# A change to a kernel

A Trainium2 kernel in Tile. Each change is traced through the code before it is run; then its result is given, and at the end why.

## The inputs

From the reference program:

~~~python
D_MODEL = 2048
BATCH = 1
SEQ = 512
DEPTH = 1
CTX_LEN = 256
GRID_W = 64
MIX_WIDTH = D_MODEL
MLSTM_HEAD_DIM = 128
MLSTM_HEADS = (MIX_WIDTH // 2) // MLSTM_HEAD_DIM
MLSTM_WIDTH = MLSTM_HEADS * MLSTM_HEAD_DIM
MLSTM_CHUNK = 128
DIFF_V_DIM = 128
DIFF_QK_DIM = DIFF_V_DIM // 2
DIFF_HEADS = (MIX_WIDTH - MLSTM_WIDTH) // DIFF_V_DIM
DIFF_WIDTH = DIFF_HEADS * DIFF_V_DIM
ROPE_FREQS = DIFF_QK_DIM // 4
ROPE_BASE = 10000.0
Q_BLOCK = 128
D_FF = 5632
CONV_W = 3
N_MOD = 6
EPS = 1e-6
OFF_MQ = 0
OFF_MK = MLSTM_WIDTH
OFF_MV = 2 * MLSTM_WIDTH
OFF_MO = 3 * MLSTM_WIDTH
OFF_MG = 4 * MLSTM_WIDTH
OFF_DQ = OFF_MG + 4 * MLSTM_HEADS
OFF_DK = OFF_DQ + DIFF_HEADS * 2 * DIFF_QK_DIM
OFF_DV = OFF_DK + DIFF_HEADS * 2 * DIFF_QK_DIM
IN_COLS = OFF_DV + DIFF_WIDTH
kernel_name = "hybrid_mlstm_diffattn_convffn_dit_block"
~~~

The reference program's inputs, by name, type and shape:

~~~text
x: float32 [1, 512, 2048]
c: float32 [1, 2048]
ctx: float32 [1, 256, 2048]
c_ctx: float32 [2048]
w_mod: float32 [1, 2048, 12288]
b_mod: float32 [1, 12288]
g_pre_mix: float32 [1, 2048]
g_post_mix: float32 [1, 2048]
w_in: float32 [1, 2048, 7200]
b_gate: float32 [1, 4, 8]
conv_qk_w: float32 [1, 3, 2048]
conv_qk_b: float32 [1, 2048]
g_mlstm: float32 [1, 1024]
lambda_q1: float32 [1, 64]
lambda_k1: float32 [1, 64]
lambda_q2: float32 [1, 64]
lambda_k2: float32 [1, 64]
g_diff: float32 [1, 128]
w_out: float32 [1, 2048, 2048]
g_pre_ffn: float32 [1, 2048]
g_post_ffn: float32 [1, 2048]
w_up: float32 [1, 2048, 11264]
conv_ffn_w: float32 [1, 3, 11264]
conv_ffn_b: float32 [1, 11264]
w_down: float32 [1, 5632, 2048]
~~~

## The kernel

This version passes the check below. Parts that the changes do not touch are left out, as marked.

~~~python
from contextlib import ExitStack
import concourse.bass as bass
import concourse.tile as tile
from concourse import mybir
F32 = mybir.dt.float32
F32R = mybir.dt.float32r
AF = mybir.ActivationFunctionType
ALU = mybir.AluOpType
AX = mybir.AxisListType
PSUM = bass.MemoryType.PSUM
DRAM = bass.MemoryType.DRAM
P = 128
D = 2048
KT = 16
TL = 512
TC = 256
TA = TL + TC
NH = 8
DFF = 5632
NFF = DFF // P
EPS = 1e-6
LAM_INIT = 0.8 - 0.6
QS = 64 ** -0.5
KS = 128 ** -0.5
MQ, MK, MV, MO, DQ, DK, DV = 0, 8, 16, 24, 32, 40, 48
MG = 56
# ... lines 27 to 33 stand in the diff
    for n, w in layout:
        out[n] = (off, off + w)
# ... lines 36 to 42 stand in the diff
    ("ident", 128), ("mf", 128), ("mb", 128), ("ones", 128), ("sel", 2),
])
class Prog:
    def __init__(self, tc, I, out):
# ... lines 47 to 66 stand in the diff
    def mm3(self, ps, whi, wlo, ahi, alo, start, stop):
        mm = self.nc.tensor.matmul
        mm(ps, whi, ahi, start=start, stop=False)
        mm(ps, whi, alo, start=False, stop=False)
        mm(ps, wlo, ahi, start=False, stop=stop)
    def setup(self, ctx):
# ... lines 73 to 80 stand in the diff
        self.ps_mm = e(tc.tile_pool(name="ps_mm", bufs=2, space=PSUM))
        self.ps_cx = e(tc.tile_pool(name="ps_cx", bufs=1, space=PSUM))
        self.ps_big = e(tc.tile_pool(name="ps_big", bufs=1, space=PSUM))
        self.ps_sm = e(tc.tile_pool(name="ps_sm", bufs=3, space=PSUM))
        self.dram = e(tc.tile_pool(name="scr", bufs=1, space=DRAM))
        self.cols = self.p_c.tile([P, NCOLS], F32, name="cols")
        self.tabs = self.p_c.tile([P, NTABS], F32, name="tabs")
        nc.sync.dma_start(self.cols, I["cols"])
        nc.sync.dma_start(self.tabs, I["tabs"])
        self.ident = self.T("ident")
        self.ones = self.T("ones")
        self.mhalf = self.p_c.tile([P, 8], F32, name="mhalf")
        nc.vector.memset(self.mhalf, -0.5)
    def C(self, n):
        a, b = COLS[n]
        return self.cols[:, a:b]
    def T(self, n):
        a, b = TABS[n]
        return self.tabs[:, a:b]
    def rstd(self, dst, ss, n, scale):
        nc = self.nc
        nc.vector.tensor_scalar(dst, ss, scale, EPS, ALU.mult, ALU.add)
# ... lines 103 to 114 stand in the diff
        pss = self.ps_sm.tile([P, 512], F32, tag="sm", name=name + "_ss")
        for j in range(n):
# ... lines 117 to 142 stand in the diff
        nc.tensor.matmul(pc[:, 2:4], res[:, 128:256], self.T("sel"), start=True, stop=True)
        a = self.C("bA")
        nc.vector.tensor_scalar(self.modc[:, kt, 0:2], pc[:, 0:2], a[:, 2 * kt:2 * kt + 1], None, ALU.add)
        nc.vector.tensor_scalar(self.modc[:, kt, 2:4], pc[:, 2:4], self.bA1[:, kt:kt + 1],
                                self.C("gpm")[:, kt:kt + 1], ALU.add, ALU.mult)
    def modulate_in(self, kt, which, x, rb, w, hi, lo):
        nc = self.nc
        s = self.modc[:, kt, 2 + which:3 + which]
        sh = self.modc[:, kt, which:which + 1]
        nc.vector.tensor_tensor(x, x, rb[:, :w], ALU.mult)
        nc.scalar.activation(hi, x, AF.Identity, bias=sh, scale=s)
        nc.vector.tensor_scalar(x, x, s, sh, ALU.mult, ALU.add)
        nc.vector.tensor_tensor(lo, x, hi.bitcast(F32), ALU.subtract)
    def modb_steps(self):
        nc, I = self.nc, self.I
        for q in range(4):
            for cc in range(4):
                acc = self.slot("macc")
                for kg in range(4):
                    raw = self.p_raw.tile([P, 2048], F32, tag="raw", name="raw")
                    nc.sync.dma_start(raw, I["wmB"][q, cc, kg])
                    for j in range(4):
                        kc = kg * 4 + j
                        c = self.csil[:, kc, 0:1]
                        r = raw[:, j * 512:(j + 1) * 512]
                        if kc == 0:
                            nc.vector.tensor_scalar(acc, r, c, None, ALU.mult)
# ... lines 170 to 206 stand in the diff
        nc.vector.memset(self.csil, 0.0)
        nc.vector.scalar_tensor_tensor(th, th, 1.0, c2, ALU.add, ALU.mult)
        nc.vector.tensor_scalar(self.csil[:, :, 0:2], th, 0.5, None, ALU.mult)
        nc.vector.tensor_scalar(self.bA1, self.C("bA").rearrange("p (k j) -> p k j", j=2)[:, :, 1], 1.0, None, ALU.add)
        lam = self.C("lam").rearrange("p (a b) -> p a b", b=64)
        lt = self.p_s.tile([P, 2, 64], F32, tag="lt", name="lt")
        l2 = self.p_s.tile([P, 2], F32, tag="l2", name="l2")
        nc.vector.tensor_tensor(lt, lam[:, 0::2, :], lam[:, 1::2, :], ALU.mult)
        nc.vector.reduce_sum(l2, lt, axis=AX.X)
# ... lines 216 to 251 stand in the diff
            nc.sync.dma_start(t.rearrange("p (k t) -> p k t", k=2), I["cT"][k // 2])
            cxs += [t[:, :TC], t[:, TC:]]
        rbc = self.rms_bcast(cxs, TC, "rc")
        self.chl = []
        for kt in range(KT):
# ... lines 257 to 298 stand in the diff
        pa = self.p_at1
        self.cos = self.slot("cos")
        self.sin = self.slot("sin")
        nc.gpsimd.dma_start(self.cos, self.I["rope"][0])
        nc.gpsimd.dma_start(self.sin, self.I["rope"][1])
        self.cw = pa.tile([P, 16, 4], F32, name="cw")
        c = self.C("cqk").rearrange("p (a b) -> p a b", b=4)
        nc.vector.tensor_scalar(self.cw[:, 0:8, :], c[:, 0:8, :], 0.5, None, ALU.mult)
        nc.vector.tensor_scalar(self.cw[:, 8:16, :], c[:, 8:16, :], 0.5 * KS, None, ALU.mult)
        self.gml = pa.tile([P, 8], F32, name="gml")
        nc.vector.tensor_scalar(self.gml, self.C("gml"), 0.5, None, ALU.mult)
        self.gdf = pa.tile([P, 1], F32, name="gdf")
        nc.vector.tensor_scalar(self.gdf, self.C("gdf"), 1.0 - LAM_INIT, None, ALU.mult)
    def gates(self, psl, psc):
        nc = self.nc
        R = 40
        bg = self.C("bg")
        pg = self.p_s
        if True:
            def g(name):
                return self.p_a3.tile([R, TA], F32, tag="a3", name=name)
# ... lines 320 to 348 left out
            ml = pg.tile([R, 6], F32, name="g_ml")
# ... lines 350 to 377 left out
                ps = self.ps_sm.tile([P, 512], F32, tag="sm", name="gt")
# ... lines 379 to 393 left out
        nc.scalar.activation(dst, src, AF.Identity, bias=w[:, 3:4], scale=w[:, 1:2])
        nc.vector.scalar_tensor_tensor(dst[:, 1:n], src[:, 0:n - 1], w[:, 0:1], dst[:, 1:n], ALU.mult, ALU.add)
        nc.vector.scalar_tensor_tensor(dst[:, 0:n - 1], src[:, 1:n], w[:, 2:3], dst[:, 0:n - 1], ALU.mult, ALU.add)
    def mlstm_qko(self, h):
        nc = self.nc
        q = self.slot("q")
        self.conv3(q, self.acc.pop(MQ + h), self.cw[:, h, :], TL)
        th = self.slot("qth")
        nc.scalar.activation(th, q, AF.Tanh)
        nc.vector.scalar_tensor_tensor(q, th, 1.0, q, ALU.add, ALU.mult)
        self.q = q
        to = self.acc.pop(MO + h)
        nc.scalar.activation(to, to, AF.Tanh, scale=0.5)
        nc.vector.tensor_scalar(to, to, 1.0, self.gml[:, h:h + 1], ALU.add, ALU.mult)
        self.to = to
        self.mrow, self.wrow = [], []
        for d in range(2):
            for i, lst in ((0, self.mrow), (1, self.wrow)):
                t = self.slot("row")
                nc.gpsimd.dma_start(t, self.row_d[i, d, h:h + 1, :].broadcast_to([P, TL]))
                lst.append(t)
    def mlstm_k(self, h, psl, psc):
        nc = self.nc
        k = self.p_a3.tile([P, 774], F32, tag="a3", name="k")
        th = self.p_a3.tile([P, 774], F32, tag="a3", name="kth")
        w = self.cw[:, 8 + h, :]
        self.conv3(k[:, 0:TC], psc, w, TC)
        self.conv3(k[:, TC:TA], psl, w, TL)
        nc.scalar.activation(th[:, :TA], k[:, :TA], AF.Tanh, scale=1.0 / KS)
        nc.vector.scalar_tensor_tensor(k[:, :TA], th[:, :TA], 1.0, k[:, :TA], ALU.add, ALU.mult)
        self.k = k
        ps = self.ps_big.tile([P, 1024], F32, tag="big", name="kt")
        for j in range(6):
            nc.tensor.transpose(ps[:, j * P:(j + 1) * P], k[:, j * P:(j + 1) * P], self.ident)
        self.kw = []
        for d in range(2):
            t = self.p_a3.tile([P, 774], F32, tag="a3", name="kw")
            r = 32 * d + h
            tv = t[:, :TA].rearrange("p (c d) -> p c d", d=P)
            pv = ps[:, :TA].rearrange("p (c d) -> p c d", d=P)
            for (a, b, s) in (((0, 5, 0),) if d == 0 else ((0, 2, 4), (3, 6, 1))):
                nc.vector.tensor_tensor(tv[:, a:b, :], pv[:, a:b, :],
                                        self.wscol[:, s:s + b - a, r:r + 1].broadcast_to([P, b - a, P]), ALU.mult)
            self.kw.append(tv)
    def v_nat(self, psl, psc, w):
        nc = self.nc
        vt = self.p_a3.tile([P, 774], F32, tag="a3", name="vt")
        nc.scalar.copy(vt[:, 0:TC], psc)
        nc.scalar.copy(vt[:, TC:TA], psl)
        ps = self.ps_big.tile([P, 1024], F32, tag="big", name="vtp")
        for j in range(6):
            nc.tensor.transpose(ps[:, j * P:(j + 1) * P], vt[:, j * P:(j + 1) * P], self.ident)
        v = self.p_a3.tile([P, 6, 129], F32, tag="a3", name="v")
# ... lines 447 to 450 left out
    def mlstm_v(self, h, psl, psc):
        self.v = self.v_nat(psl, psc, 129)
    def mlstm_rest(self, h):
        nc = self.nc
        q, k, v = self.q, self.k, self.v
        C = []
        for d in range(2):
            kw = self.kw[d]
            c = self.p_cst.tile([P, 4, 129], F32, tag="cst", name="cst")
            order = (2, 3, 4, 5) if d == 0 else (5, 4, 3, 2)
            ps = self.ps_sm.tile([P, 512], F32, tag="sm", name="st")
# ... lines 462 to 464 left out
            for i in range(3):
                blk = order[i]
                col = blk if d == 0 else blk - 2
                ps = self.ps_sm.tile([P, 512], F32, tag="sm", name="st")
                nc.tensor.matmul(ps[:, :129], kw[:, blk, :], v[:, blk, :], start=True, stop=True)
                nc.vector.scalar_tensor_tensor(c[:, i + 1, :], c[:, i, :], self.dec[:, d, h, col:col + 1],
                                               ps[:, :129], ALU.mult, ALU.add)
            C.append(c)
        pss = self.ps_sm.tile([P, 512], F32, tag="sm", name="s")
        for j in range(4):
            nc.tensor.matmul(pss[:, j * P:(j + 1) * P], k[:, TC + j * P:TC + (j + 1) * P], q[:, j * P:(j + 1) * P],
                             start=True, stop=True)
        pw, qw = [], []
        for d in range(2):
            w = self.mrow[d]
            m = self.T("mf") if d == 0 else self.T("mb")
            for j in range(4):
                col = 2 + j if d == 0 else j
                nc.vector.scalar_tensor_tensor(w[:, j * P:(j + 1) * P], self.mrow[d][:, j * P:(j + 1) * P],
                                               self.acol[:, col, 32 * d + h:32 * d + h + 1], m,
                                               ALU.subtract, ALU.max)
            nc.scalar.activation(w, w, AF.Exp, scale=-1.0)
            nc.vector.tensor_tensor(w, pss, w, ALU.mult)
            pw.append(w)
            t = self.wrow[d]
# ... lines 490 to 496 stand in the diff
            js = slice(j * P, (j + 1) * P)
            for d in range(2):
                o = po[:, d * 129:(d + 1) * 129]
                st = j if d == 0 else 3 - j
                nc.tensor.matmul(o, pw[d][:, js], v[:, 2 + j, :], start=True, stop=False)
                nc.tensor.matmul(o, qw[d][:, js], C[d][:, st, :], start=False, stop=True)
            den = self.p_s.tile([P, 2], F32, tag="den", name="den")
            fl = self.p_s.tile([P, 2], F32, tag="fl", name="fl")
            nc.vector.tensor_copy(fl[:, 0:1], self.flcol[:, 2 + j, h:h + 1])
            nc.vector.tensor_copy(fl[:, 1:2], self.flcol[:, j, 32 + h:33 + h])
            pd = po[:, 128:387:129]
            pd = po[:, :258].rearrange("p (a b) -> p a b", b=129)[:, :, 128]
            nc.vector.scalar_tensor_tensor(den, pd, -1.0, fl, ALU.mult, ALU.max)
            nc.vector.tensor_tensor(den, pd, den, ALU.max)
# ... lines 511 to 517 stand in the diff
        pt = self.ps_sm.tile([P, 512], F32, tag="sm", name="ht")
        for j in range(4):
            nc.tensor.transpose(pt[:, j * P:(j + 1) * P], hn[:, j * P:(j + 1) * P], self.ident)
        nc.vector.tensor_tensor(self.to, pt, self.to, ALU.mult)
        self.put_mix(h, self.to)
    def rope(self, dst, src):
        nc = self.nc
        t = self.slot("rot")
        nc.vector.stream_shuffle(t, src, [i ^ 16 for i in range(32)])
        nc.vector.tensor_tensor(t, t, self.sin, ALU.mult)
        nc.vector.tensor_tensor(dst, src, self.cos, ALU.mult)
        nc.vector.tensor_tensor(dst, dst, t, ALU.add)
    def diff_q(self, h):
        a = self.acc.pop(DQ + h)
        self.rope(a, a)
        self.dq = a
    def diff_k(self, h, psl, psc):
        nc = self.nc
        k = self.p_a3.tile([P, 774], F32, tag="a3", name="dk")
        nc.scalar.copy(k[:, 0:TC], psc)
        nc.scalar.copy(k[:, TC:TA], psl)
        self.rope(k[:, TC:TA], k[:, TC:TA])
        self.dk = k
    def diff_v(self, h, psl, psc):
        self.dv = self.v_nat(psl, psc, P)
    def diff_rest(self, h):
# ... lines 544 to 550 stand in the diff
            pr = []
            z = self.p_s.tile([P, 2], F32, tag="z", name="z")
            mx = self.p_s.tile([P, 2], F32, tag="mx", name="mx")
            for c in range(2):
                cs = slice(64 * c, 64 * c + 64)
                ps = self.ps_big.tile([P, 1024], F32, tag="big", name="sc")
                nc.tensor.matmul(ps[:, 0:512], q[cs, ts], k[cs, 0:512], start=True, stop=True)
                nc.tensor.matmul(ps[:, 512:TA], q[cs, ts], k[cs, 512:TA], start=True, stop=True)
                nc.vector.reduce_max(mx[:, c:c + 1], ps[:, :TA], axis=AX.X)
                nc.vector.tensor_scalar(mx[:, c:c + 1], mx[:, c:c + 1], -QS, None, ALU.mult)
                p = self.p_a3.tile([P, 774], F32, tag="a3", name="p")
                nc.scalar.activation(p[:, :TA], ps[:, :TA], AF.Exp, bias=mx[:, c:c + 1], scale=QS, accum_out=z[:, c:c + 1])
                pr.append(p)
            rz = self.p_s.tile([P, 2], F32, tag="rz", name="rz")
            cf = self.p_s.tile([P, 1], F32, tag="cf", name="cf")
            nc.vector.reciprocal(rz, z)
            nc.vector.scalar_tensor_tensor(cf, rz[:, 1:2], z[:, 0:1], self.nlam, ALU.mult, ALU.mult)
            nc.vector.scalar_tensor_tensor(pr[0][:, :TA], pr[1][:, :TA], cf, pr[0][:, :TA], ALU.mult, ALU.add)
            pt = self.ps_big.tile([P, 1024], F32, tag="big", name="pt")
            for j in range(6):
                nc.tensor.transpose(pt[:, j * P:(j + 1) * P], pr[0][:, j * P:(j + 1) * P], self.ident)
            pT = self.p_a3.tile([P, 774], F32, tag="a3", name="pT")
            nc.scalar.copy(pT[:, :TA], pt[:, :TA])
            po = self.ps_sm.tile([P, 512], F32, tag="sm", name="do")
# ... lines 575 to 581 stand in the diff
        pt = self.ps_sm.tile([P, 512], F32, tag="sm", name="ot")
        for j in range(4):
            nc.tensor.transpose(pt[:, j * P:(j + 1) * P], on[:, j * P:(j + 1) * P], self.ident)
        m = self.slot("mixd")
        nc.scalar.activation(m, pt, AF.Copy, scale=self.gdf)
        self.put_mix(8 + h, m)
    def put_mix(self, k, t):
        if k % 8 < 6:
# ... lines 590 to 693 stand in the diff
                nc.scalar.activation(u, u, AF.Silu)
                v = self.up(2 * f + 1)
                nc.vector.tensor_tensor(u, u, v, ALU.mult)
# ... lines 697 to 722 stand in the diff
    import numpy as np
    import concourse.bacc as bacc
    from concourse.bass_utils import run_bass_kernel_spmd
    f32 = np.float32
    A = {k: np.asarray(v) for k, v in inputs.items()}
    con = np.ascontiguousarray
    def colt(v):
        return v.reshape(-1, P).T
    arrays = {}
    x, cx = A["x"][0], A["ctx"][0]
    arrays["xT"] = con(x.T.reshape(KT, P, TL))
    arrays["xn"] = con(x.reshape(4, P, D))
    arrays["cT"] = con(cx.T.reshape(KT // 2, 2, P, TC).transpose(0, 2, 1, 3))
    wm = A["w_mod"][0].reshape(KT, P, 6, KT, P)
    arrays["wmA"] = con(wm[:, :, 0:2].transpose(3, 1, 0, 2, 4)).reshape(KT, P, KT * 256)
    wb = A["w_mod"][0].reshape(4, 4, P, 6, 4, 512)[:, :, :, 2:6]
    arrays["wmB"] = con(wb.transpose(3, 4, 0, 2, 1, 5)).reshape(4, 4, 4, P, 2048)
    wi = A["w_in"][0]
    g0 = 4 * 1024
    wmain = np.concatenate([wi[:, :g0], wi[:, g0 + 32:]], axis=1)
    wt = wmain.reshape(KT, P, 56, P).transpose(2, 1, 0, 3)
    wg = np.zeros((D, P), f32)
    for i, r in enumerate((0, 64, 32, 96)):
        wg[:, r:r + 8] = wi[:, g0 + 8 * i:g0 + 8 * i + 8]
# ... lines 747 to 768 stand in the diff
    put("bg", bg)
    cq = np.concatenate([A["conv_qk_w"][0], A["conv_qk_b"][0][None]], axis=0)
    put("cqk", cq.reshape(4, 16, P).transpose(2, 1, 0))
    put("gml", colt(A["g_mlstm"][0]))
    put("gdf", A["g_diff"][0])
    cf = np.concatenate([A["conv_ffn_w"][0], A["conv_ffn_b"][0][None]], axis=0)
    put("cff", cf.reshape(4, 2, NFF, P).transpose(3, 2, 1, 0))
    lam = np.concatenate([A["lambda_q1"][0], A["lambda_k1"][0], A["lambda_q2"][0], A["lambda_k2"][0]])
    put("lam", np.broadcast_to(lam, (P, 256)))
    arrays["cols"] = cols
    tabs = np.zeros((P, NTABS), f32)
    i = np.arange(P)
    tv = {
        "ident": np.eye(P), "ones": np.ones((P, P)),
        "mf": np.where(i[:, None] <= i[None, :], 0.0, 1e30),
        "mb": np.where(i[:, None] >= i[None, :], 0.0, 1e30),
        "sel": (i[:, None] % 32 == np.arange(2)[None, :]),
# ... lines 786 to 797 left out
    I = {}
    arrays = {f"in_{k}": v for k, v in arrays.items()}
    for k, v in arrays.items():
        I[k[3:]] = nc.dram_tensor(k, v.shape, mybir.dt.from_np(v.dtype), kind="ExternalInput").ap()
# ... lines 802 to 806 left out
~~~

## The check

Each version is built for the chip and then run in the instruction-level simulator with its race detector on. The run must end, and the outputs must be finite and agree with the reference within bounds. A version can fail by a data race, a semaphore race, a deadlock, NaN or inf, wrong values, a read of memory that it has not written, or a refusal by the build. The simulator fills memory that was never written with NaN and refuses most reads of bytes that still belong to an earlier tile. Tile gives a tile its slot at its first write; tiles of one tag take their slots in the order in which the code first writes them, while other ready work may be reordered; a deadlock over slots is found when the kernel is built.

## Change 1, to the kernel above

~~~diff
--- before.py
+++ after.py
@@ -27,7 +27,7 @@
 FIRST = [MQ, MQ + 1, MQ + 2, MQ + 3, MO, MO + 1, MO + 2, MO + 3, DQ, DQ + 1, DQ + 2, DQ + 3]
 KB = 2
 NKB = KT // KB
-CONST_COLS = {}
+MIXG = [[0, 1, 2, 3], [8, 9, 10, 11], [4, 5, 12, 13], [6, 7, 14, 15]]
 def _cols(layout):
     off = 0
     out = {}
@@ -36,7 +36,7 @@
         off += w
     return out, off
 COLS, NCOLS = _cols([
-    ("c2", 32), ("bA", 32), ("bBc", 32), ("gpm", 16), ("gpf", 16),
+    ("c2", 32), ("bA", 32), ("gpm", 16),
     ("bg", 1), ("cqk", 64), ("gml", 8), ("gdf", 1), ("cff", 88 * 4), ("lam", 256),
 ])
 TABS, NTABS = _cols([
@@ -47,20 +47,27 @@
         self.tc, self.nc, self.I, self.out = tc, tc.nc, I, out
     def slot(self, name, dt=F32):
         return self.p_slot.tile([P, 512], dt, tag="slot", name=name)
-    def load_w(self, src, n):
+    def load_w(self, src, n, act=False):
         raw = self.p_raw.tile([P, 2048], F32, tag="raw", name="raw")
         self.nc.sync.dma_start(raw[:, :n], src)
         his, los = [], []
-        for j in range(0, n, 512):
-            hi = self.p_w.tile([P, 512], F32R, tag="whi", name="whi")
-            lo = self.p_w.tile([P, 512], F32R, tag="wlo", name="wlo")
-            self.split(hi, lo, raw[:, j:j + 512])
+        if act:
+            bh, bl = self.act("wact"), self.act("wact")
+        for j in range(n // 512):
+            if act:
+                hi, lo = bh[:, j, :], bl[:, j, :]
+            else:
+                hi = self.p_w.tile([P, 512], F32R, tag="whi", name="whi")
+                lo = self.p_w.tile([P, 512], F32R, tag="wlo", name="wlo")
+            self.split(hi, lo, raw[:, j * 512:(j + 1) * 512])
             his.append(hi)
             los.append(lo)
         def get(o, w):
             p, q = o // 512, o % 512
             return his[p][:, q:q + w], los[p][:, q:q + w]
         return get
+    def act(self, name):
+        return self.p_act.tile([P, 4, 512], F32R, tag="act", name=name)
     def split(self, hi, lo, src):
         self.nc.scalar.copy(hi, src)
         self.nc.vector.tensor_tensor(lo, src, hi.bitcast(F32), ALU.subtract)
@@ -73,8 +80,8 @@
         nc, tc, I = self.nc, self.tc, self.I
         e = ctx.enter_context
         self.p_c = e(tc.tile_pool(name="const", bufs=1))
-        self.p_slot = e(tc.tile_pool(name="slots", bufs=36))
-        self.p_act = e(tc.tile_pool(name="acts", bufs=32))
+        self.p_slot = e(tc.tile_pool(name="slots", bufs=30))
+        self.p_act = e(tc.tile_pool(name="acts", bufs=8))
         self.p_raw = e(tc.tile_pool(name="raw", bufs=2))
         self.p_w = e(tc.tile_pool(name="w", bufs=4))
         self.p_s = e(tc.tile_pool(name="small", bufs=2))
@@ -103,12 +110,14 @@
         nc.gpsimd.tensor_tensor(dst, dst, self.mhalf[:, :n], ALU.pow)
     def rms_bcast(self, xs, w, name):
         nc = self.nc
-        acc = self.slot(name + "_acc")
+        def tmp(n):
+            return self.p_st.tile([P, 512], F32, tag=n, name=name + n, bufs=2 if n in ("rsq", "rrb") else 1)
+        acc = tmp("racc")
         for k in range(KT):
             if k == 0:
                 nc.scalar.activation(acc[:, :w], xs[0], AF.Square)
             else:
-                sq = self.slot(name + "_sq")
+                sq = tmp("rsq")
                 nc.scalar.activation(sq[:, :w], xs[k], AF.Square)
                 nc.vector.tensor_tensor(acc[:, :w], acc[:, :w], sq[:, :w], ALU.add)
         n = w // P
@@ -117,26 +126,26 @@
             nc.tensor.matmul(pss[:, j:j + 1], acc[:, j * P:(j + 1) * P], self.ones[:, 0:1], start=True, stop=True)
         r = self.p_s.tile([P, 4], F32, tag="r4", name=name + "_r")
         self.rstd(r[:, :n], pss[:, :n], n, 1.0 / D)
-        dg = self.slot(name + "_dg")
+        dg = tmp("rdg")
         for j in range(n):
             nc.vector.tensor_scalar(dg[:, j * P:(j + 1) * P], self.ident, r[:, j:j + 1], None, ALU.mult)
         psb = self.ps_sm.tile([P, 512], F32, tag="sm", name=name + "_b")
         nc.tensor.matmul(psb[:, :w], self.ones, dg[:, :w], start=True, stop=True)
-        rb = self.slot(name + "_rb")
+        rb = tmp("rrb")
         nc.scalar.copy(rb[:, :w], psb[:, :w])
         return rb
     def mod_a(self, kt):
         nc, I = self.nc, self.I
         ps = self.ps_big.tile([P, 1024], F32, tag="big", name="mod")
         for half in range(2):
-            raw = self.p_raw.tile([P, 2048], F32, tag="raw", name="raw")
+            raw = self.p_mr.tile([P, 2048], F32, tag="mraw", name="mraw")
             nc.sync.dma_start(raw, I["wmA"][kt, :, half * 2048:(half + 1) * 2048])
             for j in range(8):
                 kc = half * 8 + j
                 q = kc % 4
                 nc.tensor.matmul(ps[32 * q:32 * q + 32, :256], self.csil[:, kc, :], raw[:, j * 256:(j + 1) * 256],
                                  start=kc < 4, stop=kc >= 12, skip_group_check=True, tile_position=(0, 32 * q))
-        res = self.slot("mod_res")
+        res = self.p_st.tile([P, 256], F32, tag="mres", name="mres")
         nc.scalar.copy(res[:, :256], ps[:, :256])
         pc = self.ps_cx.tile([P, 512], F32, tag="cx", name="modc")
         nc.tensor.matmul(pc[:, 0:2], res[:, 0:128], self.T("sel"), start=True, stop=True)
@@ -170,37 +179,25 @@
                         else:
                             nc.vector.scalar_tensor_tensor(acc, r, c, acc, ALU.mult, ALU.add)
                     yield
-                pc = self.ps_cx.tile([P, 512], F32, tag="cx", name="modc2")
-                ks = slice(cc * 4, cc * 4 + 4)
-                if q in (1, 2):
-                    for j in range(4):
-                        nc.tensor.matmul(pc[:, j:j + 1], acc[:, j * P:(j + 1) * P], self.ones[:, 0:1], start=True, stop=True)
-                    b = self.C("bBc")[:, (q - 1) * 16 + cc * 4:(q - 1) * 16 + cc * 4 + 4]
-                    if q == 1:
-                        nc.vector.tensor_tensor(self.sh2[:, ks], pc[:, :4], b, ALU.add)
-                    else:
-                        nc.vector.tensor_tensor(self.s2[:, ks], pc[:, :4], b, ALU.add)
-                        nc.vector.scalar_tensor_tensor(self.s2[:, ks], self.s2[:, ks], 1.0, self.C("gpf")[:, ks], ALU.add, ALU.mult)
-                else:
-                    g = 0 if q == 0 else 1
-                    cs = slice(cc * 512, (cc + 1) * 512)
-                    rb, rg = self.slot("rb"), self.slot("rg")
-                    nc.gpsimd.dma_start(rb[0:1, :], I["rows"][g:g + 1, cs])
-                    nc.gpsimd.dma_start(rg[0:1, :], I["rows"][2 + g:3 + g, cs])
-                    nc.tensor.matmul(pc[0:1, :], self.ones[:, 0:1], acc, start=True, stop=True)
-                    nc.vector.tensor_tensor(rb[0:1, :], pc[0:1, :], rb[0:1, :], ALU.add)
-                    nc.vector.tensor_tensor(rb[0:1, :], rb[0:1, :], rg[0:1, :], ALU.mult)
-                    nc.gpsimd.dma_start(self.gg_d[g:g + 1, cs], rb[0:1, :])
+                pc = self.ps_sm.tile([P, 512], F32, tag="sm", name="modr")
+                cs = slice(cc * 512, (cc + 1) * 512)
+                rb = self.slot("rb")
+                nc.gpsimd.dma_start(rb[0:1, :], I["rows"][q:q + 1, cs])
+                nc.tensor.matmul(pc[0:1, :], self.ones[:, 0:1], acc, start=True, stop=True)
+                nc.vector.tensor_tensor(rb[0:1, :], pc[0:1, :], rb[0:1, :], ALU.add)
+                if q != 1:
+                    rg = self.slot("rg")
+                    nc.gpsimd.dma_start(rg[0:1, :], I["rows"][4 + q:5 + q, cs])
+                    nc.vector.scalar_tensor_tensor(rb[0:1, :], rb[0:1, :], 1.0 if q == 2 else 0.0, rg[0:1, :], ALU.add, ALU.mult)
+                nc.gpsimd.dma_start(self.gg_d[q:q + 1, cs], rb[0:1, :])
     def phase_in(self):
         nc, I = self.nc, self.I
         pc = self.p_c
         self.modc = pc.tile([P, KT, 4], F32, name="modc_sb")
         self.bA1 = pc.tile([P, KT], F32, name="bA1")
         self.csil = pc.tile([P, KT, 32], F32, name="csil")
-        self.sh2 = pc.tile([P, KT], F32, name="sh2")
-        self.s2 = pc.tile([P, KT], F32, name="s2")
         self.nlam = pc.tile([P, 1], F32, name="nlam")
-        self.gg_d = self.dram.tile([2, D], F32, name="gg_d")
+        self.gg_d = self.dram.tile([4, D], F32, name="gg_d")
         c2 = self.C("c2").rearrange("p (k j) -> p k j", j=2)
         th = self.p_s.tile([P, KT, 2], F32, tag="cth", name="cth")
         nc.scalar.activation(th, c2, AF.Tanh, scale=0.5)
@@ -216,36 +213,86 @@
         nc.scalar.activation(l2, l2, AF.Exp)
         nc.vector.tensor_tensor(self.nlam, l2[:, 1:2], l2[:, 0:1], ALU.subtract)
         nc.vector.tensor_scalar(self.nlam, self.nlam, -LAM_INIT, None, ALU.add)
+        self.steps = self.modb_steps()
+        self.mix = [None] * KT
+        self.mix_d = self.dram.tile([KT, P, TL], F32, name="mix_d")
+        self.acc_d = self.dram.tile([48, P, TL], F32, name="acc_d")
+        self.acc = {}
+        with self.tc.tile_pool(name="start", bufs=2) as self.p_st, \
+                self.tc.tile_pool(name="mraw", bufs=3) as self.p_mr:
+            self.startup()
+            for base in (MQ, MO, DQ):
+                self.lat_tile(base + 4)
+            self.spill([b + h for h in (1, 2, 3, 4) for b in (MQ, MO, DQ)])
+            self.context()
+        with self.tc.tile_pool(name="at1", bufs=1) as self.p_at1, \
+                self.tc.tile_pool(name="cst", bufs=2) as self.p_cst, \
+                self.tc.tile_pool(name="a3", bufs=11) as self.p_a3:
+            self.attn_setup()
+            psl, psc = self.proj(MG, True)
+            self.gates(psl, psc)
+            for h in range(NH):
+                for base in (MQ, MO, DQ):
+                    if h >= 5:
+                        self.lat_tile(base + h)
+                    elif h >= 1:
+                        t = self.slot("accr")
+                        nc.gpsimd.dma_start(t, self.acc_d[base + h])
+                        self.acc[base + h] = t
+                self.mlstm_qko(h)
+                self.mlstm_k(h, *self.proj(MK + h, True))
+                self.mlstm_v(h, *self.proj(MV + h, True))
+                self.mlstm_rest(h)
+                self.diff_q(h)
+                self.diff_k(h, *self.proj(DK + h, True))
+                self.diff_v(h, *self.proj(DV + h, True))
+                self.diff_rest(h)
+    def lat_tile(self, m):
+        ps, _ = self.proj(m, False)
+        self.acc[m] = self.slot("acc")
+        self.nc.scalar.copy(self.acc[m], ps)
+    def spill(self, ms):
+        for m in ms:
+            self.nc.gpsimd.dma_start(self.acc_d[m], self.acc.pop(m))
+    def startup(self):
+        nc, I = self.nc, self.I
         xs = []
         for k in range(KT):
             t = self.slot("xT")
             nc.sync.dma_start(t, I["xT"][k])
             xs.append(t)
         rb = self.rms_bcast(xs, TL, "rx")
-        self.lhi, self.llo = [], []
-        acc = {}
+        self.ah = [self.act("lhi") for _ in range(4)]
+        self.al = [self.act("llo") for _ in range(4)]
+        def prep(kt):
+            self.mod_a(kt)
+            hi, lo = self.hl(kt)
+            self.modulate_in(kt, 0, xs[kt], rb, TL, hi, lo)
+        for kt in range(KB):
+            prep(kt)
+        n = 0
         for kb in range(NKB):
-            for kt in range(kb * KB, (kb + 1) * KB):
-                self.mod_a(kt)
-                hi = self.p_act.tile([P, 512], F32R, tag="act", name="lhi")
-                lo = self.p_act.tile([P, 512], F32R, tag="act", name="llo")
-                self.modulate_in(kt, 0, xs[kt], rb, TL, hi, lo)
-                self.lhi.append(hi)
-                self.llo.append(lo)
             for half in range(2):
                 get = self.load_w(I["w0"][kb, half], 1536)
+                if kb + 1 < NKB:
+                    for kt in range((kb + 1) * KB + half * KB // 2, (kb + 1) * KB + (half + 1) * KB // 2):
+                        prep(kt)
                 for j in range(6):
                     m = FIRST[half * 6 + j]
-                    ps = self.ps_mm.tile([P, 512], F32, tag="mm", name="mm")
+                    n += 1
+                    if n % 5 < 2:
+                        ps = self.ps_mm.tile([P, 512], F32, tag="mm", name="mm0")
+                    else:
+                        ps = self.ps_sm.tile([P, 512], F32, tag="sm", name="mm0")
                     for k2 in range(KB):
-                        kt = kb * KB + k2
-                        self.mm3(ps, *get((j * KB + k2) * P, P), self.lhi[kt], self.llo[kt], k2 == 0, k2 == KB - 1)
+                        self.mm3(ps, *get((j * KB + k2) * P, P), *self.hl(kb * KB + k2), k2 == 0, k2 == KB - 1)
                     if kb == 0:
-                        acc[m] = self.slot("acc")
-                        nc.scalar.copy(acc[m], ps)
+                        self.acc[m] = self.slot("acc")
+                        nc.scalar.copy(self.acc[m], ps)
                     else:
-                        nc.vector.tensor_tensor(acc[m], ps, acc[m], ALU.add)
-        self.acc = acc
+                        nc.vector.tensor_tensor(self.acc[m], ps, self.acc[m], ALU.add)
+    def context(self):
+        nc, I = self.nc, self.I
         cxs = []
         for k in range(0, KT, 2):
             t = self.slot("cT")
@@ -257,42 +304,22 @@
             t = self.slot("chl", F32R)
             self.modulate_in(kt, 1, cxs[kt], rbc, TC, t[:, :TC], t[:, TC:])
             self.chl.append(t)
-        self.steps = self.modb_steps()
-        self.mix = [None] * KT
-        self.mix_d = self.dram.tile([KT, P, TL], F32, name="mix_d")
-        self.attn_setup()
-        psl, psc = self.proj(MG, True)
-        self.gates(psl, psc)
-        for h in range(NH):
-            if h >= 4:
-                for base in (MQ, MO, DQ):
-                    psl, _ = self.proj(base + h, False)
-                    acc[base + h] = self.slot("acc")
-                    nc.scalar.copy(acc[base + h], psl)
-            self.mlstm_qko(h)
-            self.mlstm_k(h, *self.proj(MK + h, True))
-            self.mlstm_v(h, *self.proj(MV + h, True))
-            self.mlstm_rest(h)
-            self.diff_q(h)
-            self.diff_k(h, *self.proj(DK + h, True))
-            self.diff_v(h, *self.proj(DV + h, True))
-            self.diff_rest(h)
-        for _ in self.steps:
-            pass
+    def hl(self, kt):
+        return self.ah[kt // 4][:, kt % 4, :], self.al[kt // 4][:, kt % 4, :]
     def proj(self, m, with_ctx):
         get = self.load_w(self.I["w1"][m], 2048)
         psl = self.ps_mm.tile([P, 512], F32, tag="mm", name="mm")
-        for kt in range(KT):
-            self.mm3(psl, *get(kt * P, P), self.lhi[kt], self.llo[kt], kt == 0, kt == KT - 1)
         psc = None
         if with_ctx:
-            psc = self.ps_cx.tile([P, 512], F32, tag="cx", name="cx")
-            for kt in range(KT):
-                c = self.chl[kt]
-                self.mm3(psc[:, :TC], *get(kt * P, P), c[:, :TC], c[:, TC:], kt == 0, kt == KT - 1)
-            psc = psc[:, :TC]
-        for _ in range(2):
-            next(self.steps, None)
+            psc = self.ps_cx.tile([P, 512], F32, tag="cx", name="cx")[:, :TC]
+        for g in range(4):
+            for kt in range(4 * g, 4 * g + 4):
+                self.mm3(psl, *get(kt * P, P), *self.hl(kt), kt == 0, kt == KT - 1)
+            if with_ctx:
+                for kt in range(4 * g, 4 * g + 4):
+                    c = self.chl[kt]
+                    self.mm3(psc, *get(kt * P, P), c[:, :TC], c[:, TC:], kt == 0, kt == KT - 1)
+        next(self.steps, None)
         return psl, psc
     def attn_setup(self):
         nc = self.nc
@@ -490,7 +517,6 @@
             nc.gpsimd.tensor_tensor(t, q, t, ALU.mult)
             qw.append(t)
         hn = self.slot("hn")
-        sq = self.slot("hsq")
         ss = self.p_s.tile([P, 4], F32, tag="hss", name="hss")
         for j in range(4):
             po = self.ps_sm.tile([P, 512], F32, tag="sm", name="o")
@@ -511,7 +537,7 @@
             nc.vector.reciprocal(den, den)
             nc.scalar.activation(hn[:, js], po[:, 0:P], AF.Copy, scale=den[:, 0:1])
             nc.vector.scalar_tensor_tensor(hn[:, js], po[:, 129:257], den[:, 1:2], hn[:, js], ALU.mult, ALU.add)
-            nc.scalar.activation(sq[:, js], hn[:, js], AF.Square, accum_out=ss[:, j:j + 1])
+            nc.scalar.activation(self.junk(), hn[:, js], AF.Square, accum_out=ss[:, j:j + 1])
         self.rstd(ss, ss, 4, 1.0 / P)
         h3 = hn.rearrange("p (a b) -> p a b", b=P)
         nc.vector.tensor_tensor(h3, h3, ss.unsqueeze(2).broadcast_to([P, 4, P]), ALU.mult)
@@ -544,7 +570,6 @@
         nc = self.nc
         q, k, v = self.dq, self.dk, self.dv
         on = self.slot("on")
-        sq = self.slot("osq")
         ss = self.p_s.tile([P, 4], F32, tag="oss", name="oss")
         for t in range(4):
             ts = slice(t * P, (t + 1) * P)
@@ -575,7 +600,7 @@
             for j in range(6):
                 nc.tensor.matmul(po[:, :P], pT[:, j * P:(j + 1) * P], v[:, j, 0:P], start=j == 0, stop=j == 5)
             nc.scalar.activation(on[:, ts], po[:, :P], AF.Copy, scale=rz[:, 0:1])
-            nc.scalar.activation(sq[:, ts], on[:, ts], AF.Square, accum_out=ss[:, t:t + 1])
+            nc.scalar.activation(self.junk(), on[:, ts], AF.Square, accum_out=ss[:, t:t + 1])
         self.rstd(ss, ss, 4, 1.0 / P)
         o3 = on.rearrange("p (a b) -> p a b", b=P)
         nc.vector.tensor_tensor(o3, o3, ss.unsqueeze(2).broadcast_to([P, 4, P]), ALU.mult)
@@ -590,104 +615,134 @@
             self.nc.gpsimd.dma_start(self.mix_d[k], t)
         else:
             self.mix[k] = t
+    def junk(self):
+        return self.p_s.tile([P, P], F32, tag="junk", name="junk")
     def get_mix(self, k):
         if self.mix[k] is None:
             self.mix[k] = self.slot("mixr")
             self.nc.gpsimd.dma_start(self.mix[k], self.mix_d[k])
         return self.mix[k]
-    def nat_group(self, wsrc, acts, y, first):
-        nc = self.nc
+    def nat_unit(self, get, acts, tt, y, cc, first, pool, tag):
+        nc = self.nc
+        ts = slice(tt * P, (tt + 1) * P)
+        ps = pool.tile([P, 512], F32, tag=tag, name="nat")
+        for j in range(4):
+            self.mm3b(ps, acts[0][j][:, ts], acts[1][j][:, ts], *get(j * 512, 512), j == 0, j == 3)
+        if first:
+            y[tt][cc] = self.slot("y")
+            nc.scalar.copy(y[tt][cc], ps)
+        else:
+            nc.vector.tensor_tensor(y[tt][cc], ps, y[tt][cc], ALU.add)
+    def nat_group(self, wsrc, acts, y, first, pool, tag):
         for cc in range(4):
             get = self.load_w(wsrc(cc), 2048)
             for tt in range(4):
-                ts = slice(tt * P, (tt + 1) * P)
-                ps = self.ps_sm.tile([P, 512], F32, tag="sm", name="nat")
-                for j, (hi, lo) in enumerate(acts):
-                    self.mm3b(ps, hi[:, ts], lo[:, ts], *get(j * 512, 512), j == 0, j == 3)
-                if first:
-                    y[tt][cc] = self.slot("y")
-                    nc.scalar.copy(y[tt][cc], ps)
-                else:
-                    nc.vector.tensor_tensor(y[tt][cc], ps, y[tt][cc], ALU.add)
+                self.nat_unit(get, acts, tt, y, cc, first, pool, tag)
+    def nat_last(self, wsrc, acts, y, pool, tag, n_act, each, post):
+        gets = [self.load_w(wsrc(cc), 2048, act=cc < n_act) for cc in range(4)]
+        for tt in range(4):
+            for cc in range(4):
+                self.nat_unit(gets[cc], acts, tt, y, cc, False, pool, tag)
+                each(tt, cc)
+            post(tt)
     def mm3b(self, ps, ahi, alo, whi, wlo, start, stop):
         mm = self.nc.tensor.matmul
         mm(ps, ahi, whi, start=start, stop=False)
         mm(ps, ahi, wlo, start=False, stop=False)
         mm(ps, alo, whi, start=False, stop=stop)
-    def row_stats(self, tiles, name):
-        nc = self.nc
-        ss = self.p_s.tile([P, 4], F32, tag="rs4", name=name)
-        r = self.p_s.tile([P, 1], F32, tag="rs1", name=name + "r")
-        for cc in range(4):
-            sq = self.slot("rsq")
-            nc.scalar.activation(sq, tiles[cc], AF.Square, accum_out=ss[:, cc:cc + 1])
-        nc.vector.reduce_sum(r, ss, axis=AX.X)
+    def stat(self, ss, cc, t):
+        self.nc.scalar.activation(self.junk5(), t, AF.Square, accum_out=ss[:, cc:cc + 1])
+    def junk5(self):
+        return self.p_x.tile([P, 512], F32, tag="junk5", name="junk5", bufs=2)
+    def stat_done(self, ss):
+        r = self.p_s.tile([P, 1], F32, tag="rs1", name="rs1")
+        self.nc.vector.reduce_sum(r, ss, axis=AX.X)
         self.rstd(r, r, 1, 1.0 / D)
         return r
-    def load_gg(self, g):
+    def load_row(self, g):
         out = []
         for cc in range(4):
-            t = self.slot("gg")
+            t = self.p_x.tile([P, 512], F32, tag="row", name="row", bufs=12)
             self.nc.sync.dma_start(t, self.gg_d[g:g + 1, cc * 512:(cc + 1) * 512].broadcast_to([P, 512]))
             out.append(t)
         return out
+    def new_ss(self):
+        return self.p_s.tile([P, 4], F32, tag="ss4", name="ss4", bufs=4)
     def phase_out(self):
         nc, I = self.nc, self.I
-        self.y = [[None] * 4 for _ in range(4)]
-        mh, ml = [], []
-        for k in range(KT):
-            hi = self.p_act.tile([P, 512], F32R, tag="act", name="mhi")
-            lo = self.p_act.tile([P, 512], F32R, tag="act", name="mlo")
-            self.split(hi, lo, self.get_mix(k))
-            mh.append(hi)
-            ml.append(lo)
-        for g in range(4):
-            self.nat_group(lambda cc: I["wo"][cc, g], [(mh[4 * g + j], ml[4 * g + j]) for j in range(4)], self.y, g == 0)
-        gg = self.load_gg(0)
-        self.hhi = [self.p_act.tile([P, 512], F32R, tag="act", name="hhi") for _ in range(KT)]
-        self.hlo = [self.p_act.tile([P, 512], F32R, tag="act", name="hlo") for _ in range(KT)]
+        self.y = y = [[None] * 4 for _ in range(4)]
         self.x1_d = self.dram.tile([4, P, D], F32, name="x1_d")
-        for tt in range(4):
-            ts = slice(tt * P, (tt + 1) * P)
-            r = self.row_stats(self.y[tt], "r1")
-            x1 = []
+        rows = {}
+        ssy = [self.new_ss() for _ in range(4)]
+        def each(tt, cc):
+            self.stat(ssy[tt], cc, y[tt][cc])
+            nc.vector.tensor_tensor(y[tt][cc], y[tt][cc], rows[0][cc], ALU.mult)
+        def post(tt):
+            r = self.stat_done(ssy[tt])
+            ss = self.p_s.tile([P, 4], F32, tag="ssx", name="ssx")
+            xs = []
             for cc in range(4):
                 xn = self.slot("xn")
                 cs = slice(cc * 512, (cc + 1) * 512)
                 nc.sync.dma_start(xn, I["xn"][tt, :, cs])
-                y = self.y[tt][cc]
-                nc.vector.scalar_tensor_tensor(y, y, r, gg[cc], ALU.mult, ALU.mult)
-                nc.vector.tensor_tensor(xn, xn, y, ALU.add)
-                nc.sync.dma_start(self.x1_d[tt, :, cs], xn)
-                x1.append(xn)
-            r2 = self.row_stats(x1, "r2")
+                nc.vector.scalar_tensor_tensor(xn, y[tt][cc], r, xn, ALU.mult, ALU.add)
+                self.stat(ss, cc, xn)
+                nc.gpsimd.dma_start(self.x1_d[tt, :, cs], xn)
+                xs.append(xn)
+            r2 = self.stat_done(ss)
             for cc in range(4):
-                nc.vector.tensor_scalar(x1[cc], x1[cc], r2, None, ALU.mult)
+                nc.vector.scalar_tensor_tensor(y[tt][cc], xs[cc], r2, rows[2][cc], ALU.mult, ALU.mult)
+                nc.vector.tensor_tensor(y[tt][cc], y[tt][cc], rows[1][cc], ALU.add)
+        for g in range(4):
+            hi, lo = self.act("mhi"), self.act("mlo")
+            for j, k in enumerate(MIXG[g]):
+                self.split(hi[:, j, :], lo[:, j, :], self.get_mix(k))
+            acts = ([hi[:, j, :] for j in range(4)], [lo[:, j, :] for j in range(4)])
+            if g < 3:
+                self.nat_group(lambda cc: I["wo"][cc, g], acts, y, g == 0, self.ps_mm, "mm")
+            else:
+                for q in (0, 1, 2):
+                    rows[q] = self.load_row(q)
+                self.nat_last(lambda cc: I["wo"][cc, g], acts, y, self.ps_mm, "mm", 3, each, post)
+        self.ah = [self.act("hhi") for _ in range(4)]
+        self.al = [self.act("hlo") for _ in range(4)]
+        for tt in range(4):
+            ts = slice(tt * P, (tt + 1) * P)
+            for cc in range(4):
                 pt = self.ps_sm.tile([P, 512], F32, tag="sm", name="xt")
                 for j in range(4):
-                    nc.tensor.transpose(pt[:, j * P:(j + 1) * P], x1[cc][:, j * P:(j + 1) * P], self.ident)
-                hf = self.slot("hf")
-                for j in range(4):
-                    k = cc * 4 + j
-                    js = slice(j * P, (j + 1) * P)
-                    s, sh = self.s2[:, k:k + 1], self.sh2[:, k:k + 1]
-                    nc.scalar.activation(self.hhi[k][:, ts], pt[:, js], AF.Identity, bias=sh, scale=s)
-                    nc.vector.tensor_scalar(hf[:, js], pt[:, js], s, sh, ALU.mult, ALU.add)
-                    nc.vector.tensor_tensor(self.hlo[k][:, ts], hf[:, js], self.hhi[k][:, ts].bitcast(F32), ALU.subtract)
+                    nc.tensor.transpose(pt[:, j * P:(j + 1) * P], y[tt][cc][:, j * P:(j + 1) * P], self.ident)
+                pt = pt.rearrange("p (a b) -> p a b", b=P)
+                self.split(self.ah[cc][:, :, ts], self.al[cc][:, :, ts], pt)
     def up(self, m):
         get = self.load_w(self.I["wu"][m], 2048)
         ps = self.ps_mm.tile([P, 512], F32, tag="mm", name="mm")
         for kt in range(KT):
-            self.mm3(ps, *get(kt * P, P), self.hhi[kt], self.hlo[kt], kt == 0, kt == KT - 1)
-        u = self.slot("u")
+            self.mm3(ps, *get(kt * P, P), *self.hl(kt), kt == 0, kt == KT - 1)
+        u = self.p_x.tile([P, 512], F32, tag="u", name="u", bufs=4)
         c = self.C("cff").rearrange("p (a b) -> p a b", b=4)
         self.conv3(u, ps, c[:, m, :], TL)
+        next(self.steps, None)
         return u
     def phase_ffn(self):
         nc, I = self.nc, self.I
-        self.y = [[None] * 4 for _ in range(4)]
-        for g in range(NFF // 4):
-            acts = []
+        self.y = y = [[None] * 4 for _ in range(4)]
+        rows = []
+        ssy = [self.new_ss() for _ in range(4)]
+        def each(tt, cc):
+            self.stat(ssy[tt], cc, y[tt][cc])
+            nc.vector.tensor_tensor(y[tt][cc], y[tt][cc], rows[cc], ALU.mult)
+        def post(tt):
+            r = self.stat_done(ssy[tt])
+            for cc in range(4):
+                x1 = self.slot("x1")
+                cs = slice(cc * 512, (cc + 1) * 512)
+                nc.sync.dma_start(x1, self.x1_d[tt, :, cs])
+                nc.vector.scalar_tensor_tensor(x1, y[tt][cc], r, x1, ALU.mult, ALU.add)
+                nc.sync.dma_start(self.out[tt, :, cs], x1)
+        NG = NFF // 4
+        for g in range(NG):
+            acts = ([], [])
             for j in range(4):
                 f = g * 4 + j
                 u = self.up(2 * f)
@@ -697,26 +752,18 @@
                 hi = self.slot("fhi", F32R)
                 lo = self.slot("flo", F32R)
                 self.split(hi, lo, u)
-                acts.append((hi, lo))
-            self.nat_group(lambda cc: I["wd"][g, cc], acts, self.y, g == 0)
-        gg = self.load_gg(1)
-        for tt in range(4):
-            r = self.row_stats(self.y[tt], "r3")
-            for cc in range(4):
-                x1 = self.slot("x1")
-                cs = slice(cc * 512, (cc + 1) * 512)
-                nc.sync.dma_start(x1, self.x1_d[tt, :, cs])
-                y = self.y[tt][cc]
-                nc.vector.scalar_tensor_tensor(y, y, r, gg[cc], ALU.mult, ALU.mult)
-                nc.vector.tensor_tensor(x1, x1, y, ALU.add)
-                nc.sync.dma_start(self.out[tt, :, cs], x1)
+                acts[0].append(hi)
+                acts[1].append(lo)
+            if g == NG - 1:
+                rows += self.load_row(3)
+                self.nat_last(lambda cc: I["wd"][g, cc], acts, y, self.ps_sm, "sm", 4, each, post)
+            else:
+                self.nat_group(lambda cc: I["wd"][g, cc], acts, y, g == 0, self.ps_sm, "sm")
     def build(self):
         with ExitStack() as ctx:
             self.setup(ctx)
-            with self.tc.tile_pool(name="at1", bufs=1) as self.p_at1, \
-                    self.tc.tile_pool(name="cst", bufs=2) as self.p_cst, \
-                    self.tc.tile_pool(name="a3", bufs=7) as self.p_a3:
-                self.phase_in()
+            self.phase_in()
+            self.p_x = ctx.enter_context(self.tc.tile_pool(name="ext", bufs=2))
             self.phase_out()
             self.phase_ffn()
 def kernel(**inputs):
@@ -747,22 +794,21 @@
     arrays["w1"] = con(np.concatenate([wt, wg.reshape(KT, P, 1, P).transpose(2, 1, 0, 3)], axis=0)).reshape(57, P, 2048)
     w0 = wt[np.array(FIRST)].reshape(2, 6, P, NKB, KB, P)
     arrays["w0"] = con(w0.transpose(3, 0, 2, 1, 4, 5)).reshape(NKB, 2, P, 6 * KB * P)
-    arrays["wo"] = con(A["w_out"][0].reshape(4, 4, P, 4, 512).transpose(3, 0, 2, 1, 4)).reshape(4, 4, P, 2048)
+    wo = A["w_out"][0].reshape(KT, P, 4, 512)[np.array(MIXG)]
+    arrays["wo"] = con(wo.transpose(3, 0, 2, 1, 4)).reshape(4, 4, P, 2048)
     wu = A["w_up"][0].reshape(KT, P, 2, NFF, P)
     arrays["wu"] = con(wu.transpose(3, 2, 1, 0, 4)).reshape(2 * NFF, P, 2048)
     wd = A["w_down"][0].reshape(NFF // 4, 4, P, 4, 512)
     arrays["wd"] = con(wd.transpose(0, 3, 2, 1, 4)).reshape(NFF // 4, 4, P, 2048)
     bm = A["b_mod"][0].reshape(6, D)
-    arrays["rows"] = con(np.stack([bm[2], bm[5], A["g_post_mix"][0], A["g_post_ffn"][0]]))
+    arrays["rows"] = con(np.stack([bm[2], bm[3], bm[4], bm[5], A["g_post_mix"][0], bm[3], A["g_pre_ffn"][0], A["g_post_ffn"][0]]))
     cols = np.zeros((P, NCOLS), f32)
     def put(n, v):
         a, b = COLS[n]
         cols[:, a:b] = v.reshape(P, b - a)
     put("c2", np.stack([colt(A["c"][0]), colt(A["c_ctx"])], axis=2))
     put("bA", np.stack([colt(bm[0]), colt(bm[1])], axis=2))
-    put("bBc", np.concatenate([colt(bm[3]), colt(bm[4])], axis=1))
     put("gpm", colt(A["g_pre_mix"][0]))
-    put("gpf", colt(A["g_pre_ffn"][0]))
     bg = np.zeros((P,), f32)
     for i, r in enumerate((0, 64, 32, 96)):
         bg[r:r + 8] = A["b_gate"][0][i]
~~~

### Trace

1. The diff, in its order.
 - `MIXG` is added; the columns `bBc` and `gpf` go.
 - `load_w` gains `act`, with `[P,4,512]` tiles of tag `act`; slots go 36→30, acts 32 tiles of 2 KiB → 8 of 8 KiB.
 - `rms_bcast` and `mod_a` move their temporaries to pools `start` and `mraw`.
 - `modb_steps` writes all four rows of `gg_d` (`[4, D]`), using a `sm` bank and slots `rb`, `rg`.
 - `phase_in` is split into startup, spill and context; `acc_d` is new; `for _ in self.steps: pass` is removed.
 - `proj` interleaves psl with psc and makes one `next` instead of two.
 - `hsq` and `osq` become `junk`.
 - `phase_out` and `phase_ffn` are rewritten around `nat_last`, `load_row` and the `ext` pool; `up` gains a `next`.
 - The host reorders `wo` and extends `rows` to 8.

2. PSUM: `ps_mm` has 2 banks, `ps_cx` 1, `ps_big` 2 (4 KiB tiles), `ps_sm` 3, which makes 8. In `proj` the psl and psc groups are now open together. Does one `start` clear the other's bits? The Trainium skill's PSUM page puts a zero region inside one 2 KiB bank, and the two tiles come from different pools and so different banks. This closes.

3. SBUF: the slots lose 6 × 2048 = 12288 bytes, acts stay at 65536, and a3 gains 4 × 3096 = 12384 before padding, so the attention phase grows by little more than the 1 KiB of `junk`, less 320 bytes of removed columns and `sh2`/`s2`. The startup pools take 14 KiB for `start` (racc 2, rsq 4, rdg 2, rrb 4, mres 2) and 24 KiB for `mraw`, 38912 bytes against 4128 + 34056 = 38184 before padding plus at1 in attention. The total cannot be formed, since some tiles of the small and at1 pools lie in lines left out. Growth is small.

4. Can the 30 slots lock?
 - Startup holds 16 xT + 12 acc = 28. The xT tiles are released after their `prep`, before the three extra `lat_tile` results.
 - After the spill of 12, three acc remain. Context needs 3 + 8 cT + 16 chl + 1 macc = 28.
 - At h=7: 16 chl, cos, sin, macc, q, to, dq, 4 rows and mixes 6 and 14 make 28. With rb and rg that is 30. A following macc or hn waits for rb, rg and the old acc, whose last readers are all issued earlier.
 No cycle is seen.

5. Can the 8 act slots lock? Startup uses 4 lhi + 4 llo. In `phase_out`, group 3 needs mhi, mlo and three pairs of wact, 2 + 6 = 8, and the fourth weight takes 4 whi and 4 wlo of `p_w`, exactly `bufs=4`. Older groups' tiles have all their readers earlier in the code. In the last FFN group four pairs take 8 slots, after the last `up` has read `ah`/`al`. This closes.

6. Does `spill` cover the reloads? It writes `acc_d` for heads 1 to 4 of MQ, MO and DQ; FIRST gives heads 0 to 3 and `lat_tile(base + 4)` gives head 4. The loop reloads 1 ≤ h ≤ 4 and computes h ≥ 5. Every reloaded row was written.

7. Host order: `MIXG[g][j]` is used both in `self.split(..., self.get_mix(k))` and in `wo`. The `rows` indices are q for the biases and 4+q for the gains: 4 g_post_mix, 6 g_pre_ffn, 7 g_post_ffn. For q=2 the scalar is 1.0, which gives (b + 1)·g. These agree.

8. Is `gg_d` complete when it is read? The drain loop has gone, so the calls of `next` decide. `modb_steps` runs q in 4, cc in 4, kg in 4 with a `yield` inside the kg loop: four yields per (q, cc). The store `nc.gpsimd.dma_start(self.gg_d[q:q + 1, cs], rb[0:1, :])` stands after the fourth yield, so it is traced only on the next resume. Item i = 4q + cc is stored at call 4(i+1) + 1: item 0 at call 5, item 5 at call 25, item 10 at call 45, item 11 at call 49.

9. Calls before `phase_out`: `proj` makes one each. The three `lat_tile(base + 4)` give 3, MG gives 1, heads 5, 6 and 7 give 3 × 3 = 9, and MK, MV, DK, DV over 8 heads give 32. The sum is 45, which agrees with 57 tiles in `w1` less the 12 of FIRST. `startup` uses `load_w` on `w0` and makes no `next`; `context` makes none. Some lines of `gates`, `mlstm_rest` and `v_nat` are left out, but the printed callers of `self.steps` are only `proj` and `up`. Call 45 stores item 10 (q=2, cc=2) and runs the first kg of item 11 (q=2, cc=3).

10. Could `phase_out` advance it before its loads? `nat_group`, `nat_unit`, `load_w`, `get_mix` and `split` contain no `next`. At g=3, `for q in (0, 1, 2): rows[q] = self.load_row(q)` reads `self.gg_d[g:g + 1, cc * 512:(cc + 1) * 512]` for cc 0 to 3. For q=2, cc=3 that is `gg_d[2, 1536:2048]`. Its only writer is item 11, due at call 49, which is the fourth `up` of `phase_ffn`. In the old code 45 × 2 = 90 calls plus the drain covered everything.

11. Can dependency tracking mend this? The load is traced before the store, so the pair is a write after a read and the store is made to wait for the load. On every schedule the load fetches 2 KiB of scratch that nothing has written. Then `post` uses `rows[2][3]` in `scalar_tensor_tensor(y[tt][cc], xs[cc], r2, rows[2][cc], ...)`, so if the load went through, what it fetched would go into `ah[3]`, `al[3]` and every FFN product. Rows 0 and 1 are complete (items 0 to 7, by call 33), and row 3 finishes at call 65, well within 45 + 88.

12. Forecast: capacity and slots appear to hold, so the build is expected to finish. The certain fault is the load of `gg_d[2, 1536:2048]` four calls of the generator too early. It is first met as a read of never-written DRAM scratch, with NaN in the FFN input as its consequence; a report as NaN is the nearest alternative.

Verdict before the run: it reads memory that it has not written, or goes out of bounds (chance of passing: 4 in 100).

### Result

The version produced NaN or inf.

~~~text
NonfiniteError: gg_d_97 has 65536 nan elements, 100%
~~~

## Trying a fix

Step 10 names this fault. The 65536 elements of `gg_d_97` are one broadcast load, 128 × 512, and 100% fits `gg_d[2, 1536:2048]`, unwritten as a whole. Four more resumes, 45 to 49, are placed before `phase_out`; the end of `phase_in` stands clear of attention's fullest slots.

~~~diff
--- before.py
+++ after.py
@@ -248,4 +248,6 @@
                 self.diff_v(h, *self.proj(DV + h, True))
                 self.diff_rest(h)
+        for _ in range(4):
+            next(self.steps, None)
     def lat_tile(self, m):
         ps, _ = self.proj(m, False)
~~~

Call 49 now traces the store of item 11 before `load_row(2)`, so the load depends on it. The call also opens item 12's `macc`, which takes the place of item 11's through `phase_out`; the slot count there stays the same. Row 3 still ends at call 65, the sixteenth `up`. All pools used outlive `phase_in`. What remains is a fault later in `phase_out` or `phase_ffn` that the NaN hid; none was found in the printed lines. Chance of passing: 88 in 100.

The patched version passed the check.

The run confirms that four more resumes before `phase_out` close the fault; the patched version was not run on a chip. "45 to 49" names five calls: the four added are 46 to 49. The patch cures the order and keeps the single `next` in `proj`. It gives up interleaving those four steps with `up`; the same four resumes just before `for q in (0, 1, 2):` in `phase_out` would also precede the loads, but that version was not run.

## Why change 1 failed

The deciding rule is Tile's: dependency tracking orders a read only behind writes traced before it. A generator's store is traced when the generator is resumed past it, so the count of resumes decides what a load can wait for. Before the change, two calls in each `proj` and the final drain put every store ahead of the loads. By the code a chip would load stale scratch into the FFN modulation, so it is harmed too (not run).

The trace in hindsight. Steps 8 to 11 decided it, and their counts hold. Step 12 names the right load but is false as to the report in "first met as a read of never-written DRAM scratch": the run reported a nonfinite `gg_d` operand, the outcome that step put second. The failing version was built and ran as far as this load; the patched version passed the whole check, which settles the build and slot doubts of steps 3 to 5 for it. Step 9 set aside left-out lines of `gates`, `mlstm_rest` and `v_nat`; the count relied on the printed callers, and both results agree with it. No second fault showed.

To carry over. When a change thins out the `next` calls of an interleaved generator or drops its final drain, count the resumes made before each consumer and check whether the store stands before or after the yield.
